# Semaphore waits for the expert-weight chunk loads in the mixture-of-experts ring

A Trainium2 kernel in raw Bass, reviewed for correctness before it was run.

## The reference

~~~python
import jax, jax.numpy as jnp
from jax import lax
import numpy as np
D_MODEL = 1024
BATCH = 1
SEQ = 256
DEPTH = 1
HEAD_DIM = 64
NSA_HEADS = D_MODEL // 128
NSA_KV_HEADS = 2
NSA_GROUP = NSA_HEADS // NSA_KV_HEADS
CMP_LEN = 32
CMP_STRIDE = 16
CMP_HIDDEN = 4 * HEAD_DIM
SLC_BLOCK = 64
SLC_TOPN = 16
WINDOW = 512
Q_BLOCK = 128
NSA_BRANCHES = 3
POOL_WINDOWS = (2, 4, 8, 16)
POOL_WIDTH = D_MODEL // 4
POOL_GROUP_DIM = POOL_WIDTH // 4
CONV_WIDTH = D_MODEL // 4
CONV_K = 3
N_BRANCHES = 3
NSA_Q_DIM = NSA_HEADS * HEAD_DIM
NSA_KV_DIM = 6 * NSA_KV_HEADS * HEAD_DIM
NSA_GATE_DIM = NSA_HEADS * NSA_BRANCHES
MERGE_GATE_DIM = N_BRANCHES * D_MODEL
IN_SIZES = (NSA_Q_DIM, NSA_KV_DIM, NSA_GATE_DIM, POOL_WIDTH, CONV_WIDTH, CONV_WIDTH, CONV_WIDTH, MERGE_GATE_DIM)
IN_DIM = NSA_Q_DIM + NSA_KV_DIM + NSA_GATE_DIM + POOL_WIDTH + 3 * CONV_WIDTH + MERGE_GATE_DIM
N_EXPERT_GROUPS = 4
EXPERTS_PER_GROUP = 8
N_EXPERTS = N_EXPERT_GROUPS * EXPERTS_PER_GROUP
EXPERT_TOP_K = 2
D_EXPERT = D_MODEL // 4
RMS_EPS = 1e-6
NEG_INF = -1e30
FORCE_SCORE = 1e30
kernel_name = 'nsa_pool_conv_hier_moe_hybrid'
def rms_norm(x, g):
    xf = x.astype(jnp.float32)
    y = xf * lax.rsqrt(jnp.mean(xf * xf, axis=-1, keepdims=True) + RMS_EPS)
    return (y * g.astype(jnp.float32)).astype(x.dtype)
def alibi_slopes(n_heads):
    return jnp.exp2(-8.0 * jnp.arange(1, n_heads + 1, dtype=jnp.float32) / n_heads)
def masked_softmax(s, mask):
    s = jnp.where(mask, s, NEG_INF)
    return jnp.where(mask, jax.nn.softmax(s, axis=-1), 0.0)
def compress_tokens(k, pe, w1, w2):
    B, T, G, Dh = k.shape
    n_sub = CMP_LEN // CMP_STRIDE
    n_cmp = T // CMP_STRIDE - n_sub + 1
    chunks = k.reshape(B, T // CMP_STRIDE, CMP_STRIDE, G, Dh)
    blocks = jnp.concatenate([chunks[:, i:i + n_cmp] for i in range(n_sub)], axis=2)
    blocks = blocks + pe[None, None, :, None, :]
    flat = blocks.transpose(0, 1, 3, 2, 4).reshape(B, n_cmp, G, CMP_LEN * Dh)
    return jax.nn.gelu(flat @ w1) @ w2
def nsa_mixer(q, kv, gate_logits, cmp_pe, cmp_w1, cmp_w2):
    B, T, _ = q.shape
    G, R, Dh = NSA_KV_HEADS, NSA_GROUP, HEAD_DIM
    q = q.reshape(B, T, G, R, Dh)
    kv = kv.reshape(B, T, 6, G, Dh)
    k_cmp = compress_tokens(kv[:, :, 0], cmp_pe[0], cmp_w1[0], cmp_w2[0])
    v_cmp = compress_tokens(kv[:, :, 1], cmp_pe[1], cmp_w1[1], cmp_w2[1])
    n_cmp = k_cmp.shape[1]
    cmp_end = (jnp.arange(n_cmp) * CMP_STRIDE + CMP_LEN - 1).astype(jnp.float32)
    n_slc = T // SLC_BLOCK
    n_sel = min(SLC_TOPN, n_slc)
    ratio = SLC_BLOCK // CMP_STRIDE
    lead = CMP_LEN // CMP_STRIDE - 1
    to_blocks = lambda a: a.reshape(B, n_slc, SLC_BLOCK, G, Dh).transpose(0, 3, 1, 2, 4)
    k_slc, v_slc = to_blocks(kv[:, :, 2]), to_blocks(kv[:, :, 3])
    pad = ((0, 0), (WINDOW, 0), (0, 0), (0, 0))
    k_win, v_win = jnp.pad(kv[:, :, 4], pad), jnp.pad(kv[:, :, 5], pad)
    gates = jax.nn.sigmoid(gate_logits).reshape(B, T, G, R, NSA_BRANCHES)
    slopes = alibi_slopes(NSA_HEADS).reshape(G, R)
    scale = HEAD_DIM ** -0.5
    b_ix = jnp.arange(B)[:, None, None, None]
    g_ix = jnp.arange(G)[None, :, None, None]
    blk_ids = jnp.arange(n_slc)
    n_qb = T // Q_BLOCK
    def block(args):
        qb, qq, gg = args
        t = qb * Q_BLOCK + jnp.arange(Q_BLOCK)
        tf = t.astype(jnp.float32)
        d_c = tf[:, None] - cmp_end[None, :]
        s = jnp.einsum('bqgrd,bcgd->bgrqc', qq, k_cmp).astype(jnp.float32) * scale - slopes[:, :, None, None] * d_c
        p_c = masked_softmax(s, d_c >= 0)
        o_c = jnp.einsum('bgrqc,bcgd->bqgrd', p_c.astype(v_cmp.dtype), v_cmp)
        imp = jnp.pad(p_c.sum(axis=2), ((0, 0), (0, 0), (0, 0), (lead, ratio * n_slc - n_cmp)))
        imp = sum(imp[..., o:o + ratio * n_slc:ratio] for o in range(ratio + lead))
        cur = t // SLC_BLOCK
        valid = blk_ids[None, :] <= cur[:, None]
        forced = (blk_ids[None, :] == 0) | (blk_ids[None, :] == cur[:, None]) | (blk_ids[None, :] == cur[:, None] - 1)
        score = jnp.where(forced, FORCE_SCORE, jnp.where(valid, imp, NEG_INF))
        _, idx = lax.top_k(score, n_sel)
        kb = k_slc[b_ix, g_ix, idx].reshape(B, G, Q_BLOCK, n_sel * SLC_BLOCK, Dh)
        vb = v_slc[b_ix, g_ix, idx].reshape(B, G, Q_BLOCK, n_sel * SLC_BLOCK, Dh)
        pos = (idx[..., None] * SLC_BLOCK + jnp.arange(SLC_BLOCK)).reshape(B, G, Q_BLOCK, n_sel * SLC_BLOCK)
        d_s = (t[:, None] - pos).astype(jnp.float32)
        s = jnp.einsum('bqgrd,bgqkd->bgrqk', qq, kb).astype(jnp.float32) * scale - slopes[None, :, :, None, None] * d_s[:, :, None]
        p_s = masked_softmax(s, (d_s >= 0)[:, :, None])
        o_s = jnp.einsum('bgrqk,bgqkd->bqgrd', p_s.astype(vb.dtype), vb)
        start = qb * Q_BLOCK
        kw = lax.dynamic_slice_in_dim(k_win, start, WINDOW + Q_BLOCK, axis=1)
        vw = lax.dynamic_slice_in_dim(v_win, start, WINDOW + Q_BLOCK, axis=1)
        pos_w = start - WINDOW + jnp.arange(WINDOW + Q_BLOCK)
        d_w = t[:, None] - pos_w[None, :]
        m_w = (pos_w[None, :] >= 0) & (d_w >= 0) & (d_w < WINDOW)
        s = jnp.einsum('bqgrd,bkgd->bgrqk', qq, kw).astype(jnp.float32) * scale - slopes[:, :, None, None] * d_w.astype(jnp.float32)
        p_w = masked_softmax(s, m_w)
        o_w = jnp.einsum('bgrqk,bkgd->bqgrd', p_w.astype(vw.dtype), vw)
        o = gg[..., 0:1] * o_c + gg[..., 1:2] * o_s + gg[..., 2:3] * o_w
        return o.reshape(B, Q_BLOCK, NSA_HEADS * Dh)
    qs = jnp.moveaxis(q.reshape(B, n_qb, Q_BLOCK, G, R, Dh), 1, 0)
    gs = jnp.moveaxis(gates.reshape(B, n_qb, Q_BLOCK, G, R, NSA_BRANCHES), 1, 0)
    out = lax.map(block, (jnp.arange(n_qb), qs, gs))
    return jnp.moveaxis(out, 0, 1).reshape(B, T, NSA_HEADS * Dh)
def pool_mixer(u, w_grp, scale):
    B, T, _ = u.shape
    ug = u.reshape(B, T, len(POOL_WINDOWS), POOL_GROUP_DIM).astype(jnp.float32)
    cs = jnp.pad(jnp.cumsum(ug, axis=1), ((0, 0), (1, 0), (0, 0), (0, 0)))
    t = jnp.arange(T)
    outs = []
    for g, w in enumerate(POOL_WINDOWS):
        lo = jnp.maximum(t + 1 - w, 0)
        cg = cs[:, :, g]
        cnt = (t + 1 - lo).astype(jnp.float32)
        outs.append((cg[:, 1:] - cg[:, lo]) / cnt[None, :, None] - ug[:, :, g])
    pooled = jnp.stack(outs, axis=2).astype(u.dtype)
    mixed = jnp.einsum('btgc,gcd->btgd', pooled, w_grp)
    return mixed.reshape(B, T, POOL_WIDTH) * scale
def short_conv_mixer(h, b_gate, c_gate, conv_w):
    z = c_gate * h
    y = lax.conv_general_dilated(z, conv_w[:, None, :], window_strides=(1,), padding=[(CONV_K - 1, 0)],
                                 dimension_numbers=('NWC', 'WIO', 'NWC'), feature_group_count=z.shape[-1])
    return b_gate * y
def hier_moe(x, wg, bg, we, be, w1, w3, w2):
    B, T, D = x.shape
    n_tok = B * T
    xt = x.reshape(n_tok, D)
    tok = jnp.arange(n_tok)
    g_logits = (xt @ wg + bg).astype(jnp.float32)
    g_prob = jax.nn.softmax(g_logits, axis=-1)
    g_sel = jnp.argmax(g_logits, axis=-1)
    e_logits = (xt @ we + be).astype(jnp.float32).reshape(n_tok, N_EXPERT_GROUPS, EXPERTS_PER_GROUP)
    e_in = e_logits[tok, g_sel]
    top_v, top_i = lax.top_k(e_in, EXPERT_TOP_K)
    top_w = jax.nn.softmax(top_v, axis=-1) * g_prob[tok, g_sel][:, None]
    expert_id = g_sel[:, None] * EXPERTS_PER_GROUP + top_i
    combine = jnp.einsum('nk,nke->ne', top_w, jax.nn.one_hot(expert_id, N_EXPERTS, dtype=jnp.float32)).astype(x.dtype)
    out = jnp.zeros_like(xt)
    for e in range(N_EXPERTS):
        h = jax.nn.silu(xt @ w1[e]) * (xt @ w3[e])
        out = out + combine[:, e:e + 1] * (h @ w2[e])
    return out.reshape(B, T, D)
def setup_inputs(seed: int = 0) -> dict:
    key = jax.random.key(seed)
    ks = jax.random.split(key, 24)
    nrm = lambda k, shape, s: jax.random.normal(k, shape, jnp.float32) * s
    L, D = DEPTH, D_MODEL
    return {
        'x': nrm(ks[0], (BATCH, SEQ, D), 1.0),
        'norm1_g': 1.0 + nrm(ks[1], (L, D), 0.02),
        'w_in': nrm(ks[2], (L, D, IN_DIM), D ** -0.5),
        'cmp_pe': nrm(ks[3], (L, 2, CMP_LEN, HEAD_DIM), 0.1),
        'cmp_w1': nrm(ks[4], (L, 2, CMP_LEN * HEAD_DIM, CMP_HIDDEN), (CMP_LEN * HEAD_DIM) ** -0.5),
        'cmp_w2': nrm(ks[5], (L, 2, CMP_HIDDEN, HEAD_DIM), CMP_HIDDEN ** -0.5),
        'w_nsa_proj': nrm(ks[6], (L, NSA_Q_DIM, D), NSA_Q_DIM ** -0.5),
        'pool_w': nrm(ks[7], (L, len(POOL_WINDOWS), POOL_GROUP_DIM, POOL_GROUP_DIM), POOL_GROUP_DIM ** -0.5),
        'pool_scale': 1.0 + nrm(ks[8], (L, POOL_WIDTH), 0.02),
        'w_pool_proj': nrm(ks[9], (L, POOL_WIDTH, D), POOL_WIDTH ** -0.5),
        'conv_w': nrm(ks[10], (L, CONV_K, CONV_WIDTH), CONV_K ** -0.5),
        'w_conv_proj': nrm(ks[11], (L, CONV_WIDTH, D), CONV_WIDTH ** -0.5),
        'w_o': nrm(ks[12], (L, D, D), D ** -0.5),
        'norm2_g': 1.0 + nrm(ks[13], (L, D), 0.02),
        'router_group_w': nrm(ks[14], (L, D, N_EXPERT_GROUPS), D ** -0.5),
        'router_group_b': nrm(ks[15], (L, N_EXPERT_GROUPS), 0.01),
        'router_expert_w': nrm(ks[16], (L, D, N_EXPERTS), D ** -0.5),
        'router_expert_b': nrm(ks[17], (L, N_EXPERTS), 0.01),
        'expert_w1': nrm(ks[18], (L, N_EXPERTS, D, D_EXPERT), D ** -0.5),
        'expert_w3': nrm(ks[19], (L, N_EXPERTS, D, D_EXPERT), D ** -0.5),
        'expert_w2': nrm(ks[20], (L, N_EXPERTS, D_EXPERT, D), D_EXPERT ** -0.5),
        'final_norm_g': 1.0 + nrm(ks[21], (D,), 0.02),
    }
def reference(x, norm1_g, w_in, cmp_pe, cmp_w1, cmp_w2, w_nsa_proj, pool_w, pool_scale, w_pool_proj,
              conv_w, w_conv_proj, w_o, norm2_g, router_group_w, router_group_b, router_expert_w,
              router_expert_b, expert_w1, expert_w3, expert_w2, final_norm_g):
    B, T, D = x.shape
    split_at = np.cumsum(IN_SIZES)[:-1].tolist()
    h = x
    for l in range(DEPTH):
        xn = rms_norm(h, norm1_g[l])
        proj = xn @ w_in[l]
        q, kv, nsa_g, pool_u, conv_h, conv_b, conv_c, merge_g = jnp.split(proj, split_at, axis=-1)
        y_nsa = nsa_mixer(q, kv, nsa_g, cmp_pe[l], cmp_w1[l], cmp_w2[l]) @ w_nsa_proj[l]
        y_pool = pool_mixer(pool_u, pool_w[l], pool_scale[l]) @ w_pool_proj[l]
        y_conv = short_conv_mixer(conv_h, conv_b, conv_c, conv_w[l]) @ w_conv_proj[l]
        mg = jax.nn.sigmoid(merge_g).reshape(B, T, N_BRANCHES, D)
        merged = mg[:, :, 0] * y_nsa + mg[:, :, 1] * y_pool + mg[:, :, 2] * y_conv
        h = h + merged @ w_o[l]
        h = h + hier_moe(rms_norm(h, norm2_g[l]), router_group_w[l], router_group_b[l],
                         router_expert_w[l], router_expert_b[l], expert_w1[l], expert_w3[l], expert_w2[l])
    return rms_norm(h, final_norm_g)
_drawn_inputs = setup_inputs
def setup_inputs(seed=0):
    import zlib
    import numpy as np
    out = dict(_drawn_inputs(seed))
    spreads = {}
    factors = {'pool_scale': 4.603,
     'router_group_b': 48.552,
     'router_expert_b': 28.335,
     'final_norm_g': 7.575,
     'cmp_pe': 5.253,
     'norm2_g': 3.387}
    for name, (base, spread) in spreads.items():
        noise = np.random.default_rng([zlib.crc32(name.encode()), seed]).standard_normal(out[name].shape)
        drawn = base * np.exp(spread * noise) if base else spread * noise
        out[name] = __import__('jax').numpy.asarray(drawn.astype(out[name].dtype))
    for name, factor in factors.items():
        out[name] = (out[name] * factor).astype(out[name].dtype)
    return out
~~~

## The kernel before

This version failed with a semaphore race:

~~~text
SemaphoreRace: PE (I-3204) waits for semaphore $126 single_in >= 48, which can be met by SP (I-190) (incremented it to 16), SP (I-192) (incremented it to 32), SP (I-194) (incremented it to 48) and also by SP (I-198) (incremented it to 64), SP (I-200) (incremented it to 80), SP (I-202) (incremented it to 96): on hardware the wait may pass after either.
~~~

Parts that the change does not touch are left out, as marked.

~~~python
from contextlib import ExitStack
import concourse.bass as bass
from concourse import mybir
ALU = mybir.AluOpType
ACT = mybir.ActivationFunctionType
AX = mybir.AxisListType
F32 = mybir.dt.float32
F32R = mybir.dt.float32r
I32 = mybir.dt.int32
P = 128
D = 1024
T = 256
NT = T // P
KT = D // P
HD = 64
HEADS = 8
KVG = 2
REP = HEADS // KVG
CMP_LEN, CMP_STRIDE = 32, 16
NCMP = T // CMP_STRIDE - CMP_LEN // CMP_STRIDE + 1
POOL_WINDOWS = (2, 4, 8, 16)
PAD = 16
CONV_K = 3
GROUPS, PER_GROUP = 4, 8
NE = GROUPS * PER_GROUP
ROWS = 1 + GROUPS
RC = ROWS * PER_GROUP
HID = D // 4
HT = HID // P
QC = D // 4
NQT = D // QC
CAP = 32
EB = P // CAP
NB = NE // EB
EPS = 1e-6
NEG = -1e30
SLOT = 2048
SLOTS = 24
SINGLES = 8
QUAD = 4
GATES = HEADS * 3
GELU_C = 0.7978845608028654
(CH_Q, CH_KV, CH_VG, CH_CK, CH_UH, CH_CV, CH_BC, CH_MG) = range(8)
N_G, N_LOOP = 6, 4
CH_NSA = CH_MG + N_G
CH_WO = CH_NSA + 1
N_CHUNKS = CH_WO + 2
VGC = 2 * P + GATES
HALF = D // 2
PROJ = 2 * HALF
SPLITS = [n for n in range(N_CHUNKS) if n not in (CH_CK, CH_CV)]
SLOT_CMP = 0
SLOT_FREE = 4
SLOT_PROJ, SLOT_PROJHI, SLOT_MIX = 7, 8, 9
SET_A, SET_B = 10, 14
SLOT_XLO, SLOT_MERGED, SLOT_O, SLOT_XHI = 18, 19, 20, 21
SLOT_ATT, SLOT_Q = 22, 23
AT = [*range(SLOTS), *range(SLOTS)]
CHUNK_SET = {n: (SET_A, SET_B)[i % 2] for i, n in enumerate(SPLITS)}
NQ1 = KT
NQ2 = NQT
NQ = NQ1 + NQ2
ROUND = 4
NC = ROUND * NQ
ECHUNK = EB * 2 * HID
MAXPASS = T // CAP
HELD = {s: [c for c in range(NC) if AT[c] == s] for s in range(SLOTS)}
# ... lines 68 to 72 left out
PR_PS = PR_G1 + KT
PR_CW = PR_PS + 2
PR_PE = PR_CW + 2 * CONV_K
PR_G2 = PR_PE + CMP_LEN
PR_N = PR_G2 + KT
K_ID = 0
K_TRI = K_ID + P
K_ONE = K_TRI + P
K_IOTA = K_ONE + P
K_SL = K_IOTA + CAP
K_RK = K_SL + HEADS
K_FOLD = K_RK + PER_GROUP
K_CAP = K_FOLD + 32
K_FOLD2 = K_CAP + MAXPASS
K_CB = K_FOLD2 + RC
K_DIST = K_CB + NT * HEADS * 16
K_CM = K_DIST + 3 * P
K_IC = K_CM + NT * 16
K_N = K_IC + 2 * T
TAKEN = 1024.0
GIVEN = 16
def build(nc, x, params, consts, front, projs, small, wgrp, vecs, routerw, routerb, experts, out):
    with ExitStack() as ctx:
        start = {}
        def sb(name, shape, dt=F32):
            start[name] = (nc.sbuf_base + 31) // 32 * 32
            return ctx.enter_context(nc.sbuf_tensor(name, shape, dt))
        def over(name, shape, base, at=0):
            return nc.alloc_sbuf_tensor_at(name, shape, F32, offset=start[base] + 4 * at)
        def sem(name):
            return ctx.enter_context(nc.semaphore(name))
        bank = [ctx.enter_context(nc.psum_tensor(f"bank{i}", [P, 512], F32)) for i in range(8)]
        h = sb("h", [P, NT, D])
        con = sb("con", [P, K_DIST])
        prm = sb("prm", [P, PR_N])
        ring = sb("ring", [P, SLOTS, SLOT])
        stat = sb("stat", [P, 64])
        part = {s: over(f"part{s}", [P, SLOT], "ring", s * SLOT) for s in range(SET_A, SET_B + 4)}
# ... lines 111 to 148 left out
        PL = PAD + T
# ... lines 150 to 216 left out
        proj_in = [sem(f"proj_in{i}") for i in range(2)]
        expert_in = [sem(f"expert_in{i}") for i in range(SLOTS // QUAD)]
        last_in = sem("last_in")
        single_in = sem("single_in")
        expert_used = sem("expert_used")
        passes_done = sem("passes_done")
# ... lines 223 to 377 left out
        def _(sp):
# ... lines 379 to 396 left out
            def single(c):
                return experts[c // NQ, c % NQ // QUAD, :, c % QUAD * ECHUNK:(c % QUAD + 1) * ECHUNK]
            def slots_of(c, n):
                return ring[:, AT[c]:AT[c] + n].rearrange("p s c -> p (s c)")
            def early(first, end):
                for c in range(first, end):
                    sp.dma_start(ring[:, c], single(c)).then_inc(expert_in[c // QUAD], 16)
            sp.dma_start(ident, consts[:, K_ID:K_ID + P]).then_inc(ident_in, 16)
            pieces = front.rearrange("n h p c -> n h (p c)")[CH_Q].rearrange("h (q p c) -> h q p c", q=2, p=P)
# ... lines 406 to 450 left out
            sp.wait_ge(pc_done, 1)
            early(SLOT_Q, SLOTS)
            front_chunk(CH_WO, 0)
            front_chunk(CH_WO, 1)
# ... lines 455 to 471 left out
            LAST = ((NC - 4, 2, expert_in[-1]), (NC - 2, 1, expert_in[-1]), (NC - 1, 1, last_in))
            for c in range(SLOTS, SLOTS + SINGLES):
                sp.wait_ge(expert_used, GIVEN + earlier(c) + 1)
                sp.dma_start(ring[:, AT[c]], single(c)).then_inc(expert_in[AT[c] // QUAD] if c % QUAD == QUAD - 1 else single_in, 16)
            for c in range(SLOTS + SINGLES, NC - QUAD, QUAD):
                sp.wait_ge(expert_used, GIVEN + earlier(c + QUAD - 1) + 1)
                sp.dma_start(slots_of(c, QUAD), experts[c // NQ, c % NQ // QUAD]).then_inc(expert_in[AT[c] // QUAD], 16)
            for c, n, sem_in in LAST:
                o = c % QUAD * ECHUNK
                sp.wait_ge(expert_used, GIVEN + earlier(c + n - 1) + 1)
                sp.dma_start(slots_of(c, n), experts[c // NQ, c % NQ // QUAD, :, o:o + n * ECHUNK]).then_inc(sem_in, 16)
            sp.wait_ge(passes_done, 1)
            passes = sp.value_load(npass[0:1, 0:1], min_val=1, max_val=MAXPASS)
            rounds = experts.rearrange("(r b) q p c -> r b q p c", b=ROUND)
            with sp.Fori(1, passes * (NB // ROUND)) as r:
                for c in range(0, NC - QUAD, QUAD):
                    sp.wait_ge(expert_used, r * NC + (GIVEN + earlier(c + QUAD - 1) + 1))
                    sp.dma_start(slots_of(c, QUAD), rounds[bass.ds(r % (NB // ROUND), 1), c // NQ, c % NQ // QUAD]
                                 .rearrange("o p c -> (o p) c")).then_inc(expert_in[AT[c] // QUAD], 16)
                for c, n, sem_in in LAST:
                    o = c % QUAD * ECHUNK
                    sp.wait_ge(expert_used, r * NC + (GIVEN + earlier(c + n - 1) + 1))
                    sp.dma_start(slots_of(c, n), rounds[bass.ds(r % (NB // ROUND), 1), c // NQ, c % NQ // QUAD, :, o:o + n * ECHUNK]
                                 .rearrange("o p c -> (o p) c")).then_inc(sem_in, 16)
            sp.wait_ge(expert_used, passes * (NC * NB // ROUND) + (GIVEN - NQ + 2))
# ... lines 497 to 1122 left out
        def _(pe):
# ... lines 1124 to 1148 left out
            XH, XL = xhi[:].bitcast(F32R), xlo[:].bitcast(F32R)
# ... lines 1150 to 1219 left out
                if n >= 2:
                    pe.wait_ge(s_max, n - 1)
                for t in range(NT):
                    ins = mm(bank[4 + u % 2][:, t * P:(t + 1) * P + t * P], qT[rows, i, t * P:(t + 1) * P],
                             kT[rows, b, 0:(t + 1) * P], start=True, stop=True)
                ins.then_inc(s_full, 1)
            def t_unit(n):
                pe.wait_ge(weighed, n + 1)
                if n >= 1:
                    pe.wait_ge(pT_done, n)
                else:
                    pe.wait_ge(poolT_done, 1)
                for c in range(3):
                    ins = nc.tensor.transpose(bank[6][:, c * P:(c + 1) * P], sP[:, n % 2, c * P:(c + 1) * P], ident)
                ins.then_inc(pT_full, 1)
            def pv_units(i, b):
                pe.wait_ge(pT_done, 4 * i + 2 * b + 2)
                if b == 0 and i > 0:
                    pe.wait_ge(o_read, i)
                elif b == 0:
                    pe.wait_ge(hid_done, 1)
                for kt in range(NT):
                    for g in range(KVG):
                        d = slice(g * HD, (g + 1) * HD)
                        q, p = (slice(0, T), slice(0, T)) if kt == 0 else (slice(P, T), slice(2 * P, 3 * P))
                        ins = mm(bank[7][d, q], vN[:, b, kt, d], sPT[g][:, p], start=(b == 0 and kt == 0), stop=(b == 1 and kt == 1))
                ins.then_inc(pv_full, 1)
            def gate(n, half, t):
                split(CH_MG + n, half)
                if half == 0 and n > 0:
                    pe.wait_ge(g_done, NT * (n - 1) + t + 1)
                whi, wlo = parts(CH_MG + n, half, HALF)
                cols = slice(t * P, (t + 1) * P)
                for k in range(4):
                    kk = 4 * half + k
                    mm(bank[t][:], XH[:, kk, cols], whi[:, k], start=(kk == 0), stop=False)
                    mm(bank[t][:], XH[:, kk, cols], wlo[:, k], start=False, stop=False)
                    ins = mm(bank[t][:], XL[:, kk, cols], whi[:, k], start=False, stop=(kk == KT - 1))
                if half == 1:
                    ins.then_inc(g_full, 1)
                elif t == NT - 1:
                    ins.then_inc(g_used, 1)
            def mixed_part(n, t):
                pe.wait_ge(mix_split, 2)
                pe.wait_ge(proj_split, n + 1)
                if n > 0:
                    pe.wait_ge(merge_done, NT * (n - 1) + t + 1)
                whi, wlo = [w[:, n % 2].bitcast(F32R).rearrange("p (k c) -> p k c", k=2) for w in (projhi, projlo)]
                ahi, alo = [w[:].bitcast(F32R).rearrange("p (a k t) -> p a k t", a=2, k=2)[:, n % 2] for w in (mixhi, mixlo)]
                cols = slice(t * P, (t + 1) * P)
                for k in range(2):
                    mm(bank[2 + t][:], ahi[:, k, cols], whi[:, k], start=(k == 0), stop=False)
                    mm(bank[2 + t][:], ahi[:, k, cols], wlo[:, k], start=False, stop=False)
                    ins = mm(bank[2 + t][:], alo[:, k, cols], whi[:, k], start=False, stop=(k == 1))
                ins.then_inc(y_full, 1)
            for i in range(N_LOOP):
                s_unit(4 * i)
                s_unit(4 * i + 1)
                gate(i, 0, 0)
                gate(i, 0, 1)
                t_unit(4 * i)
                s_unit(4 * i + 2)
                s_unit(4 * i + 3)
                gate(i, 1, 0)
                t_unit(4 * i + 1)
                gate(i, 1, 1)
                pv_units(i, 0)
                t_unit(4 * i + 2)
                mixed_part(i, 0)
                t_unit(4 * i + 3)
                mixed_part(i, 1)
                pv_units(i, 1)
            pe.wait_ge(hidT_done, 1)
            pe.wait_ge(s_max, 4 * N_LOOP)
            for g in range(KVG):
                for ht in range(2):
                    mm(bank[4][g * HD:(g + 1) * HD, 0:16], cw2[:, ht], hidT[:, ht, g, 0:16], start=(ht == 0), stop=(ht == 1))
            for g in range(KVG):
                for r in range(REP):
                    for ht in range(2):
                        ins = mm(bank[4][32 * r:32 * r + 32, 64 + g * HD:64 + (g + 1) * HD], hidT[:, 2 + ht, g], cw2[:, 2 + ht],
                                 start=(ht == 0), stop=(ht == 1))
            ins.then_inc(kc_full, 1)
            gate(4, 0, 0)
            pe.wait_ge(kc_done, 1)
            pe.wait_ge(o_read, N_LOOP)
            for g in range(KVG):
                rows = slice(g * HD, (g + 1) * HD)
                for r in range(REP):
                    ins = mm(bank[(5, 7)[g]][32 * r:32 * r + 32, 0:T], kcT[rows], qT[rows, r], start=True, stop=True)
            ins.then_inc(scT_full, 1)
            gate(4, 0, 1)
            pe.wait_ge(scT_done, 1)
            pe.wait_ge(pT_done, 4 * N_LOOP)
            for t in range(NT):
                for g in range(KVG):
                    ins = nc.tensor.transpose(bank[6][:, (2 * t + g) * P:(2 * t + g + 1) * P], scT[:, g * T + t * P:g * T + (t + 1) * P], ident)
            ins.then_inc(sc_full, 1)
            gate(4, 1, 0)
            gate(4, 1, 1)
            gate(5, 0, 0)
            pe.wait_ge(pc_done, 1)
            for t in range(NT):
                for g in range(KVG):
                    src = pc[:, t * HEADS + g * REP:t * HEADS + (g + 1) * REP].rearrange("p a c -> p (a c)")
                    ins = nc.tensor.transpose(bank[7][:, (2 * t + g) * P:(2 * t + g + 1) * P], src, ident)
            ins.then_inc(pcT_full, 1)
            gate(5, 0, 1)
            pe.wait_ge(pcT_done, 1)
            for r in range(REP):
                for g in range(KVG):
                    ins = mm(bank[4 + r // 2][g * HD:(g + 1) * HD, (r % 2) * T:(r % 2 + 1) * T], vbd[:, g, r * HD:(r + 1) * HD],
                             pcT.rearrange("p (t g) q -> p g t q", g=KVG)[:, g], start=True, stop=True)
                if r % 2:
                    ins.then_inc(oc_full, 1)
            gate(5, 1, 0)
            gate(5, 1, 1)
            pe.wait_ge(oT_done, 2)
            def nsa(a, t):
                split(CH_NSA, a)
                if a == 0:
                    pe.wait_ge(merge_done, NT * (N_LOOP - 1) + t + 1)
                whi, wlo = parts(CH_NSA, a, HALF)
                dst = bank[(2, 4)[a] + t][:]
                cols = slice(t * P, (t + 1) * P)
                OH, OL = ohi.bitcast(F32R), olo.bitcast(F32R)
                for r in range(REP):
                    mm(dst, OH[:, r, cols], whi[:, r], start=(r == 0), stop=False)
                    mm(dst, OH[:, r, cols], wlo[:, r], start=False, stop=False)
                    ins = mm(dst, OL[:, r, cols], whi[:, r], start=False, stop=(r == REP - 1))
                ins.then_inc(y_full, 1)
            def merged_turned(a):
                for t in range(NT):
                    pe.wait_ge(merge_done, NT * (N_LOOP + a) + t + 1)
                    for k in range(4):
                        c = (4 * a + k) * P
                        ins = nc.tensor.transpose(bank[(6, 4)[a] + t][:, k * P:(k + 1) * P], merged[:, t, c:c + P], ident)
                    ins.then_inc(tr_full, 1)
            def output(n, k):
                t, half = n % 2, n // 2
                whi, wlo = parts(CH_WO + k // 4, k // 2 % 2, D)
                cols, wc = slice(t * P, (t + 1) * P), slice(half * 512, (half + 1) * 512)
                MH, ML = mhi[:, k].bitcast(F32R), mlo[:, k].bitcast(F32R)
                mm(bank[n][:], MH[:, cols], whi[:, k % 2, wc], start=(k == 0), stop=False)
                mm(bank[n][:], MH[:, cols], wlo[:, k % 2, wc], start=False, stop=False)
                return mm(bank[n][:], ML[:, cols], whi[:, k % 2, wc], start=False, stop=(k == KT - 1))
            nsa(0, 0)
            nsa(0, 1)
            nsa(1, 0)
            merged_turned(0)
            nsa(1, 1)
            pe.wait_ge(g_done, NT * N_G)
            for j in range(4):
                split(CH_WO + j // 2, j % 2)
                pe.wait_ge(mlo_done, (2, 4)[j // 2])
                for n in range(4):
                    for k in (2 * j, 2 * j + 1):
                        ins = output(n, k)
                    if j == 3:
                        ins.then_inc(wo_full, 1)
                if j < 3:
                    ins.then_inc(wo_used, 1)
                if j == 0:
                    merged_turned(1)
            for k in range(KT):
                pe.wait_ge(h_done, 2 + 2 * (k // 4))
                for t in range(NT):
                    ins = nc.tensor.transpose(bank[4 + k // 2][:, (k % 2) * T + t * P:(k % 2) * T + (t + 1) * P],
                                              h[:, t, k * P:(k + 1) * P], ident)
                if k % 2:
                    ins.then_inc(h2T_full, 1)
            pe.wait_ge(small_in, 64)
            pe.wait_ge(ssq_done, NT + 1)
            for k in range(KT):
                pe.wait_ge(h2T_done[k // 4], 2)
                ins = mm(bank[0][HD * (k % 2):HD * (k % 2) + HD, 0:T], rw[:, k], h2T[k // 2][:, (k % 2) * T:(k % 2 + 1) * T], start=(k < 2), stop=(k >= KT - 2))
            ins.then_inc(lgT_full, 1)
            pe.wait_ge(lgT_done, 1)
            pe.wait_ge(ssq_done, NT + 4)
            for t in range(NT):
                ins = mm(bank[3][:, t * RC:(t + 1) * RC], lgT[:, t * P:(t + 1) * P], fold2, start=True, stop=True)
            ins.then_inc(logit_full, 1)
            for t in range(NT):
                mm(bank[4 + t][:], ident, h[:, t, 0:512], start=True, stop=False)
            for qt in (2, 3):
                for t in range(NT):
                    mm(summed(t, qt), ident, h[:, t, qt * QC:(qt + 1) * QC], start=(t == 0), stop=False)
            pe.wait_ge(mask_done, 1)
            mm(bank[1][:, 0:NT * NE], tri, flat(mask), start=True, stop=False)
            mm(bank[1][:, NE:2 * NE], ones, mask[:, 0], start=False, stop=True).then_inc(rank_full, 1)
            for t in range(NT):
                ins = mm(bank[0][:, 0:NE], ones, mask[:, t], start=(t == 0), stop=(t == NT - 1))
            ins.then_inc(count_full, 1)
            def expert(j, q, e):
                return ring[:, AT[j * NQ + q], e * 512:(e + 1) * 512]
            def second_weights(j, qt, ht, e):
                return ring[:, AT[j * NQ + NQ1 + qt], (ht * EB + e) * QC:(ht * EB + e + 1) * QC]
            def have_expert(bb, j, q):
                c = j * NQ + q
                if SLOTS <= c < SLOTS + SINGLES and c % QUAD == 0:
                    pe.wait_ge(single_in, 16 * (QUAD - 1) * ((c - SLOTS) // QUAD + 1))
                if c == NC - 1:
                    pe.wait_ge(last_in, bb * 16 + 16)
                else:
                    g = AT[c] // QUAD
                    loads = 3 if g == SLOTS // QUAD - 1 else 2
                    pe.wait_ge(expert_in[g], bb * (16 * loads) + 16 * (QUAD - 1 + turn(c) + 1 + (c == NC - 2)))
            def gather(*ks):
                for k in ks:
                    for t in range(NT):
                        ins = mm(bank[2][:, (k % 4) * P:(k % 4 + 1) * P], h[:, t, k * P:(k + 1) * P],
                                 flat(sel[:, t]), start=(t == 0), stop=(t == NT - 1))
                    if k % 4 == 3:
                        ins.then_inc(xg_full, 1)
            pe.wait_ge(sel_step, 1)
            for k in range(4):
                for t in range(NT):
                    ins = mm(bank[2 + k // 2][:, (k % 2) * P:(k % 2 + 1) * P], h[:, t, k * P:(k + 1) * P],
                             flat(sel[:, t]), start=(t == 0), stop=(t == NT - 1))
                if k % 2:
                    ins.then_inc(xg_full, 1)
            pe.wait_ge(passes_done, 1)
            passes = pe.value_load(npass[0:1, 0:1], min_val=1, max_val=MAXPASS)
            def round_of_blocks(bb, last):
                for j in range(ROUND):
                    b = bb * ROUND + j
                    pe.wait_ge(hn_done, b + 1)
                    for q in range(NQ1):
                        if q in (1, 2):
                            gather(2 * q + 2, 2 * q + 3)
                        if q == 0:
                            pe.wait_ge(xg0_done, b + 1)
                        if q == 2:
                            pe.wait_ge(xg1_done, b + 1)
                        if q == 4:
                            pe.wait_ge(xg1_done, b + 2)
                        have_expert(bb, j, q)
                        for e in range(EB):
                            ins = mm(bank[0][CAP * e:CAP * (e + 1)], xgT[:, q, CAP * e:CAP * (e + 1)],
                                     expert(j, q, e), start=(q == 0), stop=(q == NQ1 - 1))
                        if q == NQ1 - 1:
                            ins.then_inc(hid1_full, 1)
                        else:
                            ins.then_inc(expert_used, 1)
                        if q == 2:
                            pe.wait_ge(sel_done, b + 1)
                            pe.wait_ge(hT_done, b + 1)
                            for t in range(NT):
                                nc.tensor.transpose(bank[1][:, t * P:(t + 1) * P], flat(selw[:, t]), ident)
                            for t in range(NT):
                                ins = mm(bank[1][:, T:T + 1], flat(sel[:, t]), stat[:, 26 + t:27 + t], start=(t == 0), stop=(t == NT - 1))
                            ins.then_inc(cmb_full, 1)
                        if j == ROUND - 1 and q >= 4:
                            pe.wait_ge(sel_step, b + 2)
                            gather(q - 4)
                    if j < ROUND - 1:
                        pe.wait_ge(sel_step, b + 2)
                        gather(0, 1)
                    pe.wait_ge(hn_done, b + 2)
                    pe.wait_ge(cmb_done, b + 1)
                    pe.sem_inc(expert_used, 1)
                    for k in range(HT):
                        ins = nc.tensor.transpose(bank[1][:, k * P:(k + 1) * P], hN[:, k * P:(k + 1) * P], ident)
                    ins.then_inc(hT_full, 1)
                    if j < ROUND - 1:
                        gather(2)
                    pe.wait_ge(hT_done, b + 2)
                    def second(qt):
                        have_expert(bb, j, NQ1 + qt)
                        for ht in range(HT):
                            for e in range(EB):
                                ins = mm(second_out(qt, slice(CAP * e, CAP * (e + 1))), hT[:, ht, CAP * e:CAP * (e + 1)],
                                         second_weights(j, qt, ht, e), start=(ht == 0), stop=(ht == HT - 1))
                        ins.then_inc(ye_full, 1)
                    def combine(qt):
                        pe.wait_ge(yn_done, b * NQT + (qt + 1) + 1)
                        pe.sem_inc(expert_used, 1)
                        for t in range(NT):
                            ins = mm(summed(t, qt), cmbT[:, t * P:(t + 1) * P], yN[:, qt * QC:(qt + 1) * QC],
                                     start=False, stop=last and j == ROUND - 1 and (qt == 1 or qt > 1 and t == NT - 1))
                        ins.then_inc(comb_done, 1)
                    second(0)
                    if j < ROUND - 1:
                        gather(3)
                    second(1)
                    combine(0)
                    if j < ROUND - 1:
                        second(2)
                        combine(1)
                    else:
                        combine(1)
                        second(2)
                        combine(2)
                    second(3)
                    if j < ROUND - 1:
                        combine(2)
                    combine(3)
            with pe.Fori(0, passes * (NB // ROUND) - 1) as bb:
                round_of_blocks(bb, False)
            round_of_blocks(pe.value_load(npass[0:1, 1:2], min_val=1, max_val=MAXPASS * (NB // ROUND) - 1), True)
def constants():
    import numpy as np
    c = np.zeros((P, K_N), np.float32)
    q = np.arange(P)[:, None]
    far = np.float32(-1e34)
    c[:, K_ID:K_ID + P] = np.eye(P)
    key = np.arange(P)[None, :]
    c[:, K_DIST:K_DIST + P] = np.where(key <= q, key - q, far)
    key = np.arange(2 * P)[None, :]
    c[:, K_DIST + P:K_DIST + 3 * P] = np.where(key <= q + P, key - (q + P), far)
    c[:, K_TRI:K_TRI + P] = (q < np.arange(P)[None, :]) + TAKEN * np.eye(P)
    c[:, K_ONE:K_ONE + P] = 1.0
    c[:, K_IOTA:K_IOTA + CAP] = TAKEN + np.arange(CAP)
    slopes = 2.0 ** (-8.0 * np.arange(1, HEADS + 1) / HEADS)
    for t in range(NT):
        d = t * P + q - (np.arange(16)[None, :] * CMP_STRIDE + CMP_LEN - 1)
        ok = (d >= 0) & (np.arange(16)[None, :] < NCMP)
        c[:, K_CM + t * 16:K_CM + (t + 1) * 16] = ok
        for hd in range(HEADS):
            o = K_CB + (t * HEADS + hd) * 16
            c[:, o:o + 16] = np.where(ok, -slopes[hd] * d, far)
    tt = np.arange(T)
    for a in range(2):
        for g in range(2):
            c[g * HD:(g + 1) * HD, K_IC + a * T:K_IC + (a + 1) * T] = 1.0 / np.minimum(tt + 1, POOL_WINDOWS[2 * a + g])
    c[:, K_SL:K_SL + HEADS] = slopes
    c[:, K_FOLD:K_FOLD + 32] = q % 32 == np.arange(32)[None, :]
    c[:, K_CAP:K_CAP + MAXPASS] = CAP * np.arange(MAXPASS)
    c[:, K_FOLD2:K_CB] = q % HD == np.arange(RC)[None, :]
    c[:, K_RK:K_RK + PER_GROUP] = PER_GROUP - np.arange(PER_GROUP)
    return c
def kernel(**inputs):
    import numpy as np
    import concourse.bacc as bacc
    from concourse.bass_utils import run_bass_kernel_spmd as run
    a = {k: np.asarray(v) for k, v in inputs.items()}
    def tiles(w):
        return w.reshape(-1, P, w.shape[1]).transpose(1, 0, 2).reshape(P, -1)
    w_in = a["w_in"][0]
    o_kv, o_gate = HEADS * HD, HEADS * HD + 6 * KVG * HD
    o_u = o_gate + GATES
    o_m = o_u + 4 * 256
    wq = w_in[:, 0:o_kv].reshape(D, KVG, REP, HD).transpose(0, 2, 1, 3).reshape(D, HEADS * HD)
    front = np.zeros((N_CHUNKS, 2, P, SLOT), np.float32)
    def put(n, w, by_columns=True):
        for half, part in enumerate(np.split(w, 2, axis=1 if by_columns else 0)):
            part = tiles(part)
            front[n, half, :, 0:part.shape[1]] = part
    def gate(i, c0, n):
        return w_in[:, o_m + i * D + c0:o_m + i * D + c0 + n]
    k_cmp, v_cmp, k_slc, v_slc, k_win, v_win = (w_in[:, o_kv + P * i:o_kv + P * (i + 1)] for i in range(6))
    put(CH_Q, wq)
    front[CH_Q] = front[CH_Q].reshape(2, P, 2, SLOT // 2).transpose(0, 2, 1, 3).reshape(2, P, SLOT)
    put(CH_KV, np.concatenate([k_cmp, v_cmp, k_slc, k_win], axis=1))
    put(CH_VG, np.concatenate([v_slc, v_win, w_in[:, o_gate:o_u]], axis=1), False)
    put(CH_UH, w_in[:, o_u:o_u + 512])
    put(CH_BC, w_in[:, o_u + 512:o_m])
    put(CH_CK, a["cmp_w1"][0, 0], False)
    put(CH_CV, a["cmp_w1"][0, 1], False)
    for i, (m, c0) in enumerate(((1, 0), (2, 0), (1, HALF), (2, HALF), (0, 0), (0, HALF))):
        put(CH_MG + i, gate(m, c0, HALF), False)
    projs = np.stack([tiles(a[("w_pool_proj", "w_conv_proj")[i % 2]][0][:, HALF * (i // 2):HALF * (i // 2 + 1)])
                      for i in range(N_LOOP)])
    put(CH_NSA, a["w_nsa_proj"][0].reshape(KVG, REP, HD, D).transpose(1, 0, 2, 3).reshape(HEADS * HD, D))
    for i in range(2):
        put(CH_WO + i, a["w_o"][0][512 * i:512 * i + 512], False)
    params = np.concatenate([
        a["norm1_g"][0].reshape(KT, P), a["pool_scale"][0].reshape(2, P), a["conv_w"][0].reshape(2 * CONV_K, P),
        a["cmp_pe"][0].reshape(CMP_LEN, P), a["norm2_g"][0].reshape(KT, P)]).T
    wgrp = np.zeros((P, 2, P), np.float32)
    for g in range(4):
        o = (g % 2) * HD
        wgrp[o:o + HD, g // 2, o:o + HD] = a["pool_w"][0, g]
    w1 = a["expert_w1"][0].reshape(NB, EB, NQ1, P, HID)
    w3 = a["expert_w3"][0].reshape(NB, EB, NQ1, P, HID)
    w2 = a["expert_w2"][0].reshape(NB, EB, HT, P, NQT, QC)
    experts = np.concatenate([
        np.concatenate([w1, w3], axis=4).transpose(0, 2, 3, 1, 4).reshape(NB, NQ1, P, ECHUNK),
        w2.transpose(0, 4, 3, 2, 1, 5).reshape(NB, NQ2, P, ECHUNK)], axis=1)
    experts = experts.reshape(NB, NQ // QUAD, QUAD, P, ECHUNK).transpose(0, 1, 3, 2, 4).reshape(NB, NQ // QUAD, P, QUAD * ECHUNK)
    arrays = {
        "x": a["x"][0],
        "params": params,
        "consts": constants(),
        "front": front,
        "projs": projs,
        "small": tiles(a["cmp_w2"][0].reshape(2 * HID, HD)),
        "wgrp": wgrp.reshape(P, 2 * P),
        "vecs": a["final_norm_g"][None],
        "routerw": tiles(np.concatenate([np.pad(a["router_group_w"][0], ((0, 0), (0, PER_GROUP - GROUPS))), a["router_expert_w"][0],
                                            np.zeros((D, HD - RC), np.float32)], axis=1)),
        "routerb": np.concatenate([a["router_group_b"][0], np.full(PER_GROUP - GROUPS, NEG, np.float32), a["router_expert_b"][0]])[None],
        "experts": experts,
    }
    nc = bacc.Bacc("TRN2", target_bir_lowering=False, num_devices=1, dynamic_dma_scratch_size=256)
    args, feed = [], {}
    for name, v in arrays.items():
        feed[f"in_{name}"] = np.ascontiguousarray(v)
        args.append(nc.dram_tensor(f"in_{name}", v.shape, F32, kind="ExternalInput").ap())
    args.append(nc.dram_tensor("out_y", (T, D), F32, kind="ExternalOutput").ap())
    build(nc, *args)
# ... lines 1621 to 1623 left out
~~~

## The change

The expert weights stream through a 24-slot ring. The first eight refills (chunks 24 to 31) are loaded one slot at a time so that each can start as soon as its slot is free. Six of these loads report on `single_in`, and the last of each group of four reports on the group's `expert_in`. The earlier wait for half of the `single_in` total could be met by either group's loads, so the tensor engine now waits for the full count of both groups before it uses either one.

~~~diff
--- before.py
+++ after.py
@@ -1416,9 +1416,9 @@
                 return ring[:, AT[j * NQ + NQ1 + qt], (ht * EB + e) * QC:(ht * EB + e + 1) * QC]
             def have_expert(bb, j, q):
                 c = j * NQ + q
                 if SLOTS <= c < SLOTS + SINGLES and c % QUAD == 0:
-                    pe.wait_ge(single_in, 16 * (QUAD - 1) * ((c - SLOTS) // QUAD + 1))
+                    pe.wait_ge(single_in, 16 * (QUAD - 1) * (SINGLES // QUAD))
                 if c == NC - 1:
                     pe.wait_ge(last_in, bb * 16 + 16)
                 else:
                     g = AT[c] // QUAD
~~~

## The check

The check is the build for the chip, then a run in the instruction-level simulator with its race detector on. The run must end, and the outputs must be finite and agree with the reference within bounds. The ways it can end:

A. it passes
B. a data race: two accesses to the same memory (SBUF, PSUM or DRAM) that nothing orders, a PSUM bank conflict among them
C. a semaphore race: a wait that different increments can meet, or an increment or clear that is not ordered with a wait and can change what the wait sees
D. deadlock or hang: instructions wait on each other for ever, whether the build finds the cycle, the simulator stops, or the run times out
E. NaN or inf turns up in an output or on the way
F. wrong values: finite, but they differ from the reference by more than the check allows
G. a read of memory that was never written or still holds another tile's data, or an access out of bounds
H. the build refuses the kernel: no space, an operand or instruction that the hardware rules do not allow, or a check of the builder such as low-precision accumulation
I. the chip stops the program with an error

## The review, before the run

**The changed wait.** `SINGLES // QUAD` is 2, so both waits (c = 24 and c = 28) now ask for 16·3·2 = 96. Chunks 24, 25, 26, 28, 29 and 30 post to `single_in`, 16 each, 96 in all. No other line shown posts to it. Only the complete set satisfies 96, so the reported ambiguity on this semaphore is gone. In later rounds the value stays at 96 and the wait passes at once. Those rounds load the same chunks as quads on `expert_in`, so nothing is missed.

**Deadlock from waiting longer.** The wait at c = 24 now needs chunk 30, whose load waits for `expert_used >= GIVEN + earlier(30) + 1`. `AT` repeats 0..23 twice, so `earlier(30)` should be 6. PE has consumed chunks 0 to 23 by then, so the load is already released. Safe.

**`expert_in[0]` and `expert_in[1]`.** The four early loads give 64. Chunks 27 and 31 each take their group to 80. PE asks 16·(3+0+1) = 64 for the first holder and 80 for the second. Chunk 27's load waits until PE has used chunk 3, which follows PE's wait for 64. Round 1's quad load of slots 0..3 waits for chunk 27 to be used, which follows the wait for 80. Ordered.

**Groups 2 to 4.** They follow the same chain, with one quad load per turn after the four early loads, two per later round, matching `loads = 2`. Safe.

**`last_in`.** It receives one load of 16 per round, and PE waits `bb * 16 + 16`. The next round's load waits for chunk 23 of that round, after PE's previous `last_in` wait. Safe.

**`expert_used` counts.** Each block gives seven increments from q = 0..6, one `sem_inc` after `cmb_done`, and four in `combine`. That is 12 = `NQ`, or 48 per round. This is consistent with `r * NC`.

**`expert_in[5]`, the place that deserves the least trust.** `LAST` splits the final quad as `(NC - 4, 2, expert_in[-1]), (NC - 2, 1, expert_in[-1]), (NC - 1, 1, last_in)`. Two separate DMAs therefore post to one semaphore:

- The early loads bring it to 64.
- Chunks 44 and 45 add 16, giving 80.
- Chunk 46 adds 16, giving 96.

PE waits 16·(3+1+1) = 80 at c = 44 and 96 at c = 46. The second wait needs everything. The first needs only one of two loads.

What orders chunk 46's load against the wait for 80? SP issues the pair at `expert_used >= 16 + 22` and chunk 46 at `>= 16 + 23`. Both are released when PE finishes chunks 21 and 22, about twenty chunks before PE reaches chunk 44. SP waits for no completion between the two. Both can be in flight or landed when PE waits for 80, so the value can be reached by chunk 46's load while the pair is incomplete.

Sharing the SP queue does not help. The Trainium skill's "DMA: Bandwidth & Descriptors" says that two DMAs in flight on one semaphore can satisfy a count before the earlier one has landed. The reported failure also involved DMAs that were all issued by SP, so the detector does not accept queue order between their increments of one semaphore.

This has the same form as the repaired wait: a partial threshold with interchangeable increments. The old run stopped at c = 24 and had not reached c = 44 of round 0. The `Fori` rounds repeat the pattern with `bb * 48 + 80`.

The doubt is whether the detector reports it. If it counts only increments landed before the wait passes, a DMA-bound PE could slip through.

**Memory, layout, numerics.** The change touches no address, shape, dtype or PSUM bank. A stricter wait cannot add a data race on chunks 24 to 31. Values are unaffected if the loads arrive.

Chances: A 36%, B 3%, C 55%, D 2%, E 0.5%, F 2%, G 0.5%, H 0.5%, I 0.5%.

Forecast: C.

## The result

The version failed with a semaphore race.

~~~text
SemaphoreRace: PE (I-3422) waits for semaphore $124 expert_in5 >= 80, which can be met by SP (I-212) (incremented it to 80) and also by SP (I-214) (incremented it to 96): on hardware the wait may pass after either.
~~~

## The repair

A later version passed the same check. Against the failing version:

~~~diff
--- before.py
+++ after.py
@@ -210,18 +210,19 @@
         ident_in = sem("ident_in")
         con_in = sem("con_in")
         prm_in = sem("prm_in")
         small_in = sem("small_in")
         vec_in = sem("vec_in")
         first_in = [sem(f"first_in{half}") for half in range(2)]
         chunk_in = {s: sem(f"chunk_in{s}") for s in (0, 1, 2, 3, *range(SET_A, SET_B + 4, 2))}
         proj_in = [sem(f"proj_in{i}") for i in range(2)]
         expert_in = [sem(f"expert_in{i}") for i in range(SLOTS // QUAD)]
+        last_but_one_in = sem("last_but_one_in")
         last_in = sem("last_in")
         single_in = sem("single_in")
         expert_used = sem("expert_used")
         passes_done = sem("passes_done")
         out_done = sem("out_done")
         dve_step = sem("dve_step")
         zeros_set = sem("zeros_set")
         ssq_done = sem("ssq_done")
         rstd_done = sem("rstd_done")
@@ -463,19 +464,19 @@
             sp.wait_ge(tr_full, 2 * NT)
             early(SLOT_MERGED, SLOT_O)
             sp.wait_ge(wo_used, 2)
             early(SET_A + 2, SET_B)
             sp.wait_ge(wo_used, 3)
             early(SET_B, SET_B + 2)
             sp.wait_ge(wo_full, 4)
             early(SET_B + 2, SLOT_MERGED)
             early(SLOT_XHI, SLOT_ATT)
-            LAST = ((NC - 4, 2, expert_in[-1]), (NC - 2, 1, expert_in[-1]), (NC - 1, 1, last_in))
+            LAST = ((NC - 4, 2, expert_in[-1]), (NC - 2, 1, last_but_one_in), (NC - 1, 1, last_in))
             for c in range(SLOTS, SLOTS + SINGLES):
                 sp.wait_ge(expert_used, GIVEN + earlier(c) + 1)
                 sp.dma_start(ring[:, AT[c]], single(c)).then_inc(expert_in[AT[c] // QUAD] if c % QUAD == QUAD - 1 else single_in, 16)
             for c in range(SLOTS + SINGLES, NC - QUAD, QUAD):
                 sp.wait_ge(expert_used, GIVEN + earlier(c + QUAD - 1) + 1)
                 sp.dma_start(slots_of(c, QUAD), experts[c // NQ, c % NQ // QUAD]).then_inc(expert_in[AT[c] // QUAD], 16)
             for c, n, sem_in in LAST:
                 o = c % QUAD * ECHUNK
                 sp.wait_ge(expert_used, GIVEN + earlier(c + n - 1) + 1)
@@ -1414,22 +1415,22 @@
                 return ring[:, AT[j * NQ + q], e * 512:(e + 1) * 512]
             def second_weights(j, qt, ht, e):
                 return ring[:, AT[j * NQ + NQ1 + qt], (ht * EB + e) * QC:(ht * EB + e + 1) * QC]
             def have_expert(bb, j, q):
                 c = j * NQ + q
                 if SLOTS <= c < SLOTS + SINGLES and c % QUAD == 0:
                     pe.wait_ge(single_in, 16 * (QUAD - 1) * (SINGLES // QUAD))
                 if c == NC - 1:
                     pe.wait_ge(last_in, bb * 16 + 16)
+                elif c == NC - 2:
+                    pe.wait_ge(last_but_one_in, bb * 16 + 16)
                 else:
-                    g = AT[c] // QUAD
-                    loads = 3 if g == SLOTS // QUAD - 1 else 2
-                    pe.wait_ge(expert_in[g], bb * (16 * loads) + 16 * (QUAD - 1 + turn(c) + 1 + (c == NC - 2)))
+                    pe.wait_ge(expert_in[AT[c] // QUAD], bb * 32 + 16 * (QUAD - 1 + turn(c) + 1))
             def gather(*ks):
                 for k in ks:
                     for t in range(NT):
                         ins = mm(bank[2][:, (k % 4) * P:(k % 4 + 1) * P], h[:, t, k * P:(k + 1) * P],
                                  flat(sel[:, t]), start=(t == 0), stop=(t == NT - 1))
                     if k % 4 == 3:
                         ins.then_inc(xg_full, 1)
             pe.wait_ge(sel_step, 1)
             for k in range(4):
~~~

## Which parts matter

Each of these was run through the same check:

- only the part of the repair at lines 219 to 219 (from `last_in = sem("last_in")`) of the failing version: failed with a semaphore race, as before
- the repair without its part at lines 472 to 472 (from `LAST = ((NC - 4, 2, expert_in[-1]), (NC - 2, 1, expert_in[-1]), (NC - `) of the failing version: failed with a semaphore race, as before
- the repair without its part at lines 1423 to 1426 (from `else:`) of the failing version: deadlocked ("DeadlockException: Deadlock detected! / simulate(): machine quiescent with 40 timeline(s) still parked — deadlock: /   core 0 I-1412: parked on SemWait { wait: SyncWait { sync_type: semaphore, id: 219, ant_name: Some("xg_full"), wait_mode: sem_ge_reg, wait_value: None, wait_reg: Some("DVE_tmp_1409") }, receive_overhead_ns: 7 }")

## Why

**Cause.** In the failing version two DMAs that nothing orders post to `expert_in[-1]`, and the wait for chunks 44 and 45 counts only one of them. The lines are `LAST = ((NC - 4, 2, expert_in[-1]), (NC - 2, 1, expert_in[-1]), (NC - 1, 1, last_in))` on SP and `pe.wait_ge(expert_in[g], bb * (16 * loads) + 16 * (QUAD - 1 + turn(c) + 1 + (c == NC - 2)))` on PE. The changed `single_in` line has no part in this. `LAST` was already there in the version before.

**Arithmetic of the message.** Group 5 is slots 20 to 23. Its four early loads bring `expert_in5` to 64. The load of chunks 44 and 45 adds 16 and gives 80. The load of chunk 46 adds 16 and gives 96.

The SP numbers fit. In the earlier message the six `single_in` loads are I-190, 192, 194 and I-198, 200, 202. That leaves 196 for chunk 27 and 204 for chunk 31, two numbers per wait and load. The range from 32 to 44 in steps of 4 gives three quad loads, 206, 208 and 210. Then I-212 is chunks 44 and 45, and I-214 is chunk 46.

PE asks for 80 only when `bb` is 0, since a later round adds 48 each. The formula gives 80 for c = 44 and for c = 45, taking `turn` as 1 there, which the printed value supports. Which of the two calls I-3422 belongs to is not shown. Chunk 46 asks for 96, which needs both loads and is unambiguous.

**Why nothing orders them.** Before each of the two loads SP waits only on `expert_used`, that is, for the old slot contents to be consumed. It does not wait for the pair to complete before it issues chunk 46. Either increment can therefore supply the 16 that takes the count from 64 to 80.

**The repair.**
- The declaration of `last_but_one_in` alone changes nothing. Run alone, it still failed with the race.
- The `LAST` line sends chunk 46 to `last_but_one_in`. In the first round `expert_in5` then receives only the pair after its early loads, so 80 needs every load posted so far. Without this line the repair still failed with a semaphore race.
- The new branch in `have_expert` makes PE wait on `last_but_one_in` for chunk 46. It also reduces the group's count to `bb * 32`, because group 5 now gets two loads per round, like the others. Without this part the run deadlocked.

The deadlock follows from the counts. With the old waits and the new `LAST`, `expert_in5` stops at 80 in the first round, while `second(2)` on PE asks for 96 at chunk 46. The next load that would post to it is the following round's quad into slots 20 to 23. That load comes later in SP's code and waits for chunk 47 to be used, which comes after `second(2)` in PE's code. So PE waits for SP and SP for PE. The printed timeline, parked on `xg_full`, would then be a follower, since PE raises `xg_full` next in `gather` of the following block. Only one of the 40 parked timelines is printed, so this chain is read from the code.

This is a cure and not a way to quiet the check: when PE waits for 80 at chunks 44 and 45 in the first round, the four early loads and the pair are all that can have been posted to `expert_in5`, and chunk 46 is waited for on a semaphore of its own. The `single_in` wait for 96 stays in the version that passed, so the check accepts that earlier change.

**Not settled.** A wait for the full 96 at chunks 44 and 45 might also work, at the price of waiting for chunk 46 earlier (not run). The bodies of `turn` and `earlier` are left out.

## On a chip

It could do harm on a chip: the Trainium skill's "DMA: Bandwidth & Descriptors" says that each participating engine posts its own +1, that two in-flight DMAs sharing a semaphore can fill each other's count, and that stale data was seen that way on trn2. Here PE could multiply with the old contents of slots 20 and 21 while part of the pair's load is still in flight. Both loads are issued about twenty chunks ahead of use, so how often this would happen is not shown.

## The review in hindsight

The forecast was right and named the exact wait. The deciding step was to go beyond the edited line and list every poster to each semaphore of the ring. For group 5 the review found 64, then 80 from chunks 44 and 45, then 96 from chunk 46. It then asked whether SP waits for one load before issuing the other: "SP waits for no completion between the two." These are the two increments, to 80 and to 96, that the message names.

A second useful step was to take from the first failure that the increments of loads issued by one engine on one semaphore do not count as ordered by that alone, and that the earlier run had stopped at c = 24 before reaching c = 44.

It left 36% on a pass because the detector might count only increments that landed before the wait. The first message did not settle that. It lists the loads that brought the count to 64, 80 and 96 as able to meet the wait for 48, but does not say whether they had landed before the wait passed. There is no larger flaw. The review also correctly cleared the other groups, `last_in` and the changed `single_in` wait, all of which stand in the version that passed.

## What to carry to other kernels

When a race report leads to a fix of one wait, list every other semaphore that several DMAs share and look for the same form: a threshold below the total that unordered loads can reach. The run stops at the first report, so a second fault of the same kind can lie further on. For each wait, check whether every load that can have been posted by then is needed to reach its count; where one is not, find what guarantees that the loads the wait is for have landed, or give each in-flight load its own semaphore. Change the poster and the waiter's counts together: moving only the poster deadlocked here.
